# FFN split-weight and hidden-activation tiles moved to per-slot tags with staggered start offsets, plus a spacer tile in the constant pool and early declarations in the shared SBUF pool `xs`

A Trainium2 kernel in Tile, reviewed for correctness before it was run.

## The reference

~~~python
import jax, jax.numpy as jnp
from jax import lax
import numpy as np
D_MODEL = 2048
BATCH = 1
SEQ = 256
DEPTH = 2
N_EVEN = (DEPTH + 1) // 2
N_ODD = DEPTH // 2
NORM_EPS = 1e-6
CONV_DIM = D_MODEL // 2
CONV_WIDTH = 3
RWKV_DIM = D_MODEL // 2
RWKV_HEAD = 64
RWKV_HEADS = RWKV_DIM // RWKV_HEAD
W_LORA = 64
A_LORA = 64
G_LORA = 160
GN_EPS = 64e-5
RWKV_IN = 3 * RWKV_DIM + W_LORA + A_LORA + G_LORA
EVEN_IN = 3 * CONV_DIM + RWKV_IN
EVEN_OUT = CONV_DIM + RWKV_DIM
POOL_WINDOWS = (2, 4, 8, 16)
POOL_GROUP = D_MODEL // 16
POOL_DIM = len(POOL_WINDOWS) * POOL_GROUP
MLA_HEADS = 12
Q_LORA = 512
KV_LORA = 512
QK_NOPE = 128
QK_ROPE = 64
V_HEAD = 128
ROPE_THETA = 10000.0
ATTN_BLOCK = 128
ODD_IN = POOL_DIM + Q_LORA + KV_LORA + QK_ROPE
ODD_OUT = POOL_DIM + MLA_HEADS * V_HEAD
D_FF = ((8 * D_MODEL + 3 * 256 - 1) // (3 * 256)) * 256
kernel_name = 'hybrid_conv_rwkv7_pool_mla_trunk'
def rms_norm(x, g):
    xf = x.astype(jnp.float32)
    y = xf * lax.rsqrt(jnp.mean(xf * xf, axis=-1, keepdims=True) + NORM_EPS)
    return (y * g.astype(jnp.float32)).astype(x.dtype)
def shift_seq(u, n):
    return jnp.pad(u, ((0, 0), (n, 0), (0, 0)))[:, :u.shape[1]]
def short_conv_mixer(p, conv_w):
    b_gate, c_gate, h = jnp.split(p, 3, axis=-1)
    u = c_gate * h
    y = conv_w[:, 2] * u + conv_w[:, 1] * shift_seq(u, 1) + conv_w[:, 0] * shift_seq(u, 2)
    return b_gate * y
def wkv7_scan(r, decay, k, v, kk, a):
    bsz, _, nh, n = r.shape
    def step(state, inp):
        r_t, w_t, k_t, v_t, kk_t, a_t = inp
        sa = jnp.einsum('bhvk,bhk->bhv', state, -kk_t)
        state = (state * w_t[:, :, None, :]
                 + sa[..., None] * (kk_t * a_t)[:, :, None, :]
                 + v_t[..., None] * k_t[:, :, None, :])
        y_t = jnp.einsum('bhvk,bhk->bhv', state, r_t)
        return state, y_t
    xs = tuple(jnp.moveaxis(t, 1, 0) for t in (r, decay, k, v, kk, a))
    init = jnp.zeros((bsz, nh, n, n), jnp.float32)
    _, ys = lax.scan(step, init, xs)
    return jnp.moveaxis(ys, 0, 1)
def rwkv7_mixer(p, mu, w0, w2, a0, a2, g2, k_k, k_a, r_k, ln_w, ln_b):
    bsz, s = p.shape[:2]
    p = p.astype(jnp.float32)
    p = p + (shift_seq(p, 1) - p) * mu
    r, k, v, xw, xa, xg = jnp.split(
        p, [RWKV_DIM, 2 * RWKV_DIM, 3 * RWKV_DIM, 3 * RWKV_DIM + W_LORA,
            3 * RWKV_DIM + W_LORA + A_LORA], axis=-1)
    w = -jax.nn.softplus(-(w0 + jnp.tanh(xw) @ w2)) - 0.5
    a = jax.nn.sigmoid(a0 + xa @ a2)
    g = jax.nn.sigmoid(xg) @ g2
    hs = lambda t: t.reshape(bsz, s, RWKV_HEADS, RWKV_HEAD)
    kk = hs(k * k_k)
    kk = kk / jnp.maximum(jnp.linalg.norm(kk, axis=-1, keepdims=True), 1e-12)
    k = k * (1.0 + (a - 1.0) * k_a)
    r, k, v, a, w = hs(r), hs(k), hs(v), hs(a), hs(w)
    decay = jnp.exp(-jnp.exp(w))
    y = wkv7_scan(r, decay, k, v, kk, a)
    mean = jnp.mean(y, axis=-1, keepdims=True)
    var = jnp.mean(jnp.square(y - mean), axis=-1, keepdims=True)
    y = ((y - mean) * lax.rsqrt(var + GN_EPS)).reshape(bsz, s, RWKV_DIM) * ln_w + ln_b
    bonus = jnp.sum(r * k * r_k, axis=-1, keepdims=True) * v
    y = y + bonus.reshape(bsz, s, RWKV_DIM)
    return y * g
def pool_mixer(u, pool_w, pool_scale):
    bsz, s = u.shape[:2]
    uf = u.astype(jnp.float32)
    cs = jnp.cumsum(uf, axis=1)
    pos = jnp.arange(s)
    diffs = []
    for gi, win in enumerate(POOL_WINDOWS):
        sl = slice(gi * POOL_GROUP, (gi + 1) * POOL_GROUP)
        c = cs[..., sl]
        count = jnp.minimum(pos + 1, win).astype(jnp.float32)[None, :, None]
        diffs.append((c - shift_seq(c, win)) / count - uf[..., sl])
    d = jnp.stack(diffs, axis=2)
    y = jnp.einsum('bsgi,gio->bsgo', d, pool_w).reshape(bsz, s, POOL_DIM)
    return y * pool_scale
def rope_tables(positions):
    inv = 1.0 / (ROPE_THETA ** (jnp.arange(0, QK_ROPE, 2, dtype=jnp.float32) / QK_ROPE))
    ang = positions.astype(jnp.float32)[..., None] * inv
    return jnp.cos(ang), jnp.sin(ang)
def apply_rope(t, cos, sin):
    t = t.astype(jnp.float32)
    t1, t2 = jnp.split(t, 2, axis=-1)
    c, s = cos[:, :, None, :], sin[:, :, None, :]
    return jnp.concatenate([t1 * c - t2 * s, t1 * s + t2 * c], axis=-1)
def mla_mixer(q_lat, kv_lat, k_pe, q_norm, w_uq, kv_norm, w_ukv, cos, sin):
    bsz, s = q_lat.shape[:2]
    q = (rms_norm(q_lat, q_norm) @ w_uq).reshape(bsz, s, MLA_HEADS, QK_NOPE + QK_ROPE)
    kv = (rms_norm(kv_lat, kv_norm) @ w_ukv).reshape(bsz, s, MLA_HEADS, QK_NOPE + V_HEAD)
    q_nope = q[..., :QK_NOPE].astype(jnp.float32)
    q_pe = apply_rope(q[..., QK_NOPE:], cos, sin)
    k_nope = kv[..., :QK_NOPE].astype(jnp.float32)
    v = kv[..., QK_NOPE:].astype(jnp.float32)
    k_pe = apply_rope(k_pe[:, :, None, :], cos, sin)[:, :, 0]
    scale = (QK_NOPE + QK_ROPE) ** -0.5
    outs = []
    for i in range(s // ATTN_BLOCK):
        s0, e = i * ATTN_BLOCK, (i + 1) * ATTN_BLOCK
        sc = (jnp.einsum('bqhd,bkhd->bhqk', q_nope[:, s0:e], k_nope[:, :e])
              + jnp.einsum('bqhr,bkr->bhqk', q_pe[:, s0:e], k_pe[:, :e])) * scale
        mask = (s0 + jnp.arange(ATTN_BLOCK))[:, None] >= jnp.arange(e)[None, :]
        pr = jax.nn.softmax(jnp.where(mask, sc, -1e30), axis=-1)
        outs.append(jnp.einsum('bhqk,bkhd->bqhd', pr, v[:, :e]))
    o = jnp.concatenate(outs, axis=1)
    return o.reshape(bsz, s, MLA_HEADS * V_HEAD)
def swiglu(x, wg, wu, wd):
    return (jax.nn.silu(x @ wg) * (x @ wu)) @ wd
def setup_inputs(seed: int = 0) -> dict:
    key = jax.random.key(seed)
    ks = iter(jax.random.split(key, 40))
    nrm = lambda shape, fan_in: jax.random.normal(next(ks), shape, jnp.float32) * (fan_in ** -0.5)
    gain = lambda shape: 1.0 + 0.02 * jax.random.normal(next(ks), shape, jnp.float32)
    x = jax.random.normal(next(ks), (BATCH, SEQ, D_MODEL), jnp.float32)
    offs = jax.random.randint(next(ks), (BATCH, 1), 0, 1024, dtype=jnp.int32)
    positions = (offs + jnp.arange(SEQ, dtype=jnp.int32)[None, :]).astype(jnp.int32)
    return {
        'x': x,
        'positions': positions,
        'ev_norm': gain((N_EVEN, D_MODEL)),
        'ev_w_in': nrm((N_EVEN, D_MODEL, EVEN_IN), D_MODEL),
        'ev_conv_w': nrm((N_EVEN, CONV_DIM, CONV_WIDTH), CONV_WIDTH),
        'ev_mu': jax.random.uniform(next(ks), (N_EVEN, RWKV_IN), jnp.float32),
        'ev_w0': jax.random.uniform(next(ks), (N_EVEN, RWKV_DIM), jnp.float32, -6.5, -1.5),
        'ev_w2': nrm((N_EVEN, W_LORA, RWKV_DIM), W_LORA),
        'ev_a0': 0.1 * jax.random.normal(next(ks), (N_EVEN, RWKV_DIM), jnp.float32),
        'ev_a2': nrm((N_EVEN, A_LORA, RWKV_DIM), A_LORA),
        'ev_g2': nrm((N_EVEN, G_LORA, RWKV_DIM), G_LORA),
        'ev_k_k': 0.85 + 0.05 * jax.random.normal(next(ks), (N_EVEN, RWKV_DIM), jnp.float32),
        'ev_k_a': 1.0 + 0.05 * jax.random.normal(next(ks), (N_EVEN, RWKV_DIM), jnp.float32),
        'ev_r_k': 0.1 * jax.random.normal(next(ks), (N_EVEN, RWKV_HEADS, RWKV_HEAD), jnp.float32),
        'ev_ln_w': gain((N_EVEN, RWKV_DIM)),
        'ev_ln_b': 0.02 * jax.random.normal(next(ks), (N_EVEN, RWKV_DIM), jnp.float32),
        'ev_w_out': nrm((N_EVEN, EVEN_OUT, D_MODEL), EVEN_OUT),
        'od_norm': gain((N_ODD, D_MODEL)),
        'od_w_in': nrm((N_ODD, D_MODEL, ODD_IN), D_MODEL),
        'od_pool_w': nrm((N_ODD, len(POOL_WINDOWS), POOL_GROUP, POOL_GROUP), POOL_GROUP),
        'od_pool_scale': 0.5 + 0.1 * jax.random.normal(next(ks), (N_ODD, POOL_DIM), jnp.float32),
        'od_q_norm': gain((N_ODD, Q_LORA)),
        'od_w_uq': nrm((N_ODD, Q_LORA, MLA_HEADS * (QK_NOPE + QK_ROPE)), Q_LORA),
        'od_kv_norm': gain((N_ODD, KV_LORA)),
        'od_w_ukv': nrm((N_ODD, KV_LORA, MLA_HEADS * (QK_NOPE + V_HEAD)), KV_LORA),
        'od_w_out': nrm((N_ODD, ODD_OUT, D_MODEL), ODD_OUT),
        'ffn_norm': gain((DEPTH, D_MODEL)),
        'ffn_w_gate': nrm((DEPTH, D_MODEL, D_FF), D_MODEL),
        'ffn_w_up': nrm((DEPTH, D_MODEL, D_FF), D_MODEL),
        'ffn_w_down': nrm((DEPTH, D_FF, D_MODEL), D_FF),
        'final_norm': gain((D_MODEL,)),
    }
def reference(x, positions, ev_norm, ev_w_in, ev_conv_w, ev_mu, ev_w0, ev_w2, ev_a0, ev_a2,
              ev_g2, ev_k_k, ev_k_a, ev_r_k, ev_ln_w, ev_ln_b, ev_w_out, od_norm, od_w_in,
              od_pool_w, od_pool_scale, od_q_norm, od_w_uq, od_kv_norm, od_w_ukv, od_w_out,
              ffn_norm, ffn_w_gate, ffn_w_up, ffn_w_down, final_norm):
    dt = x.dtype
    cos, sin = rope_tables(positions)
    h = x
    for layer in range(DEPTH):
        j = layer // 2
        if layer % 2 == 0:
            p = rms_norm(h, ev_norm[j]) @ ev_w_in[j]
            ya = short_conv_mixer(p[..., :3 * CONV_DIM], ev_conv_w[j])
            yb = rwkv7_mixer(p[..., 3 * CONV_DIM:], ev_mu[j], ev_w0[j], ev_w2[j], ev_a0[j],
                             ev_a2[j], ev_g2[j], ev_k_k[j], ev_k_a[j], ev_r_k[j],
                             ev_ln_w[j], ev_ln_b[j])
            mix = jnp.concatenate([ya.astype(dt), yb.astype(dt)], axis=-1)
            h = h + mix @ ev_w_out[j]
        else:
            p = rms_norm(h, od_norm[j]) @ od_w_in[j]
            o1 = POOL_DIM
            o2 = o1 + Q_LORA
            o3 = o2 + KV_LORA
            yc = pool_mixer(p[..., :o1], od_pool_w[j], od_pool_scale[j])
            yd = mla_mixer(p[..., o1:o2], p[..., o2:o3], p[..., o3:], od_q_norm[j],
                           od_w_uq[j], od_kv_norm[j], od_w_ukv[j], cos, sin)
            mix = jnp.concatenate([yc.astype(dt), yd.astype(dt)], axis=-1)
            h = h + mix @ od_w_out[j]
        h = h + swiglu(rms_norm(h, ffn_norm[layer]), ffn_w_gate[layer], ffn_w_up[layer],
                       ffn_w_down[layer])
    return rms_norm(h, final_norm)
_drawn_inputs = setup_inputs
def setup_inputs(seed=0):
    import zlib
    import numpy as np
    out = dict(_drawn_inputs(seed))
    spreads = {}
    factors = {'ev_w2': 3.799,
     'ev_a0': 3.843,
     'ev_k_k': 3.753,
     'ev_k_a': 2.951,
     'ev_ln_w': 8.0,
     'ev_ln_b': 7.576,
     'od_norm': 8.0,
     'od_q_norm': 8.0,
     'od_kv_norm': 8.0,
     'ffn_norm': 3.361,
     'final_norm': 2.767}
    for name, (base, spread) in spreads.items():
        noise = np.random.default_rng([zlib.crc32(name.encode()), seed]).standard_normal(out[name].shape)
        drawn = base * np.exp(spread * noise) if base else spread * noise
        out[name] = __import__('jax').numpy.asarray(drawn.astype(out[name].dtype))
    for name, factor in factors.items():
        out[name] = (out[name] * factor).astype(out[name].dtype)
    return out
~~~

## The kernel before

This version passed the check below.

Parts that the change does not touch are left out, as marked.

~~~python
import math
import numpy as np
import concourse.bacc as bacc
import concourse.bass as bass
import concourse.tile as tile
from concourse import mybir
from concourse.bass_utils import run_bass_kernel_spmd
F32 = mybir.dt.float32
F32R = mybir.dt.float32r
I32 = mybir.dt.int32
AF = mybir.ActivationFunctionType
ALU = mybir.AluOpType
AX = mybir.AxisListType
PSUM = bass.MemoryType.PSUM
P = 128
T = 256
D = 2048
KT = D // P
DFF = 5632
NFB = DFF // 512
NORM_EPS = 1e-6
GN_EPS = 64e-5
KAPPA = math.exp(-0.5)
HEADS = 12
SCALE = (128 + 64) ** -0.5
WINDOWS = (2, 4, 8, 16)
WBUFS = 4
WARM = 10
HALVES = ((0, 6), (6, NFB))
XPOS, APOS, SPOS = [(0, 1), (1, 0), (1, 2)], [(2, 0), (2, 1)], 1
GAPS = dict(
    dn=6, mod=2, sol=2, dt=11, mrg0=1, mrg=2, h1=1, h2=1, h3=1, post=1, p1=3, p2=4, p3=1, odd=4, st=4, gn=5,
)
EVEN_ORDER = (("rkv", 0, 4), ("conv", 0, 3), ("rkv", 4, 8), ("conv", 3, 8))
PK = {}
_o = 0
for _n, _w in (
    ("g_ev", 16), ("g_ff0", 16), ("g_od", 16), ("g_ff1", 16), ("mu", 27), ("w0", 8), ("a0", 8),
    ("k_k", 8), ("k_a", 8), ("r_k", 8), ("ln_w", 8), ("ln_b", 8), ("conv", 24), ("q_norm", 4),
    ("kv_norm", 4), ("pscale", 4), ("inv", 1), ("pcnt", 64),
):
    PK[_n] = (_o, _o + _w)
    _o += _w
NPK = _o
class Trunk:
    def __init__(self, tc, a):
        self.tc, self.nc, self.a = tc, tc.nc, a
    def mm(self, out, lhsT, rhs, start, stop):
        return self.nc.tensor.matmul(out, lhsT, rhs, start=start, stop=stop)
    def pk(self, name, j=0, n=1):
        o = PK[name][0] + j
        return self.pkt[:, o : o + n]
    def ps(self, tag="sm"):
        return self.psum.tile([P, 512], F32, tag=tag, name=tag, bufs=4)
    def load_next(self):
        if not self.blocks:
            return
        src = self.blocks[0]
        w = self.wp.tile([P, 1024], F32, tag="w", name="w", bufs=WBUFS)
        o = self.half * 1024
        if isinstance(src, list):
            for i in range(2):
                self.nc.sync.dma_start(
                    out=w[:, i * 512 : i * 512 + 512], in_=src[2 * self.half + i]
                )
            end = self.half
        else:
            self.nc.sync.dma_start(out=w, in_=src[:, o : o + 1024])
            end = o + 1024 == src.shape[-1]
        self.loaded.append((w, 0))
        self.half = 0 if end else 1
        if end:
            self.blocks.pop(0)
    def split_next(self):
        nc = self.nc
        w, i = self.loaded.pop(0)
        if i == 0:
            self.loaded.insert(0, (w, 1))
        sl = slice(i * 512, i * 512 + 512)
        hi = self.wp.tile([P, 512], F32R, tag="wh", name="wh", bufs=6)
        lo = self.wp.tile([P, 512], F32R, tag="wl", name="wl", bufs=6)
        nc.scalar.activation(hi, w[:, sl], AF.Copy)
        nc.vector.tensor_tensor(out=lo, in0=w[:, sl], in1=hi.bitcast(F32), op=ALU.subtract)
        self.pend.append((hi, lo))
        if i == 1:
            self.load_next()
    def fill(self):
        while len(self.pend) <= self.ahead and self.loaded:
            self.split_next()
    def quarter(self):
        self.fill()
        self.tick()
        return self.pend.pop(0)
    def later(self, n, fn):
        self.delayed.append([n, fn])
    def tick(self):
        for d in self.delayed:
            d[0] -= 1
        while self.delayed and self.delayed[0][0] <= 0:
            self.delayed.pop(0)[1]()
        self.wait -= 1
        while self.lane and self.wait <= 0:
            self.step()
    def step(self):
        n = next(self.lane[0], None)
        if n is None:
            self.lane.pop(0)
        else:
            self.wait = n
    def flush(self):
        while self.delayed:
            self.delayed.pop(0)[1]()
    def drain(self, gen=None):
        while self.lane and (gen is None or any(g is gen for g in self.lane)):
            self.step()
    def xtiles(self):
        xh = [self.xs.tile([P, 4, T], F32R, tag="xh", name="xh") for _ in range(4)]
        xl = [self.xs.tile([P, 4, T], F32R, tag="xl", name="xl") for _ in range(4)]
        return [(xh[k // 4][:, k % 4], xl[k // 4][:, k % 4]) for k in range(16)]
    def split(self, dst, src, scale=None):
        nc = self.nc
        hi, lo = dst
        if scale is None:
            nc.scalar.activation(hi, src, AF.Copy)
            nc.vector.tensor_tensor(out=lo, in0=src, in1=hi.bitcast(F32), op=ALU.subtract)
        else:
            nc.scalar.activation(hi, src, AF.Copy, scale=scale)
            nc.vector.scalar_tensor_tensor(
                out=lo, in0=src, scalar=scale, in1=hi.bitcast(F32),
                op0=ALU.mult, op1=ALU.subtract,
            )
    def gemm_wt(self, X, n=4, tag="mm"):
        out = self.ps(tag)[:, :T]
        for i in range(n):
            hi, lo = self.quarter()
            for j in range(4):
                kt, sl = 4 * i + j, slice(j * P, j * P + P)
                xh, xl = X[kt]
                self.mm(out, hi[:, sl], xh, kt == 0, False)
                self.mm(out, hi[:, sl], xl, False, False)
                self.mm(out, lo[:, sl], xh, False, kt == 4 * n - 1)
        return out
    def gemm_tok(self, X, kcs, out=None, stop=True):
        new = out is None
        out = out or [self.ps("mm"), self.ps("mm")]
        kts = [4 * kc + j for kc in kcs for j in range(4)]
        for i, kt in enumerate(kts):
            hi, lo = self.quarter()
            xh, xl = X[kt]
            for t in range(2):
                ts = slice(t * P, t * P + P)
                self.mm(out[t], xh[:, ts], hi, new and i == 0, False)
                self.mm(out[t], xl[:, ts], hi, False, False)
            for t in range(2):
                ts = slice(t * P, t * P + P)
                self.mm(out[t], xh[:, ts], lo, False, stop and i == len(kts) - 1)
        return out
    def transpose_nb(self, X, gname, nb):
        nc = self.nc
        for kt in range(4 * nb, 4 * nb + 4, 2):
            pt = self.ps()
            for j in range(2):
                for t in range(2):
                    nc.tensor.transpose(
                        pt[:, j * T + t * P : j * T + t * P + P],
                        self.h[:, t, (kt + j) * P : (kt + j + 1) * P],
                        self.ident,
                    )
            for j in range(2):
                self.split(X[kt + j], pt[:, j * T : (j + 1) * T], self.pk(gname, kt + j))
    def sumsq(self, ssq, t, nb):
        nc = self.nc
        junk = self.tp.tile([P, 512], F32, tag="junk", name="junk", bufs=1)
        nc.scalar.activation(
            junk, self.h[:, t, nb * 512 : nb * 512 + 512], AF.Square,
            accum_out=ssq[:, t, nb : nb + 1],
        )
    def rstd_tok(self, ssq):
        nc = self.nc
        r = self.xs.tile([P, 2], F32, tag="rstd", name="rstd", bufs=2)
        nc.vector.tensor_reduce(out=r, in_=ssq, axis=AX.X, op=ALU.add)
        nc.vector.tensor_scalar(
            out=r, in0=r, scalar1=1.0 / D, scalar2=NORM_EPS, op0=ALU.mult, op1=ALU.add
        )
        nc.gpsimd.tensor_tensor(out=r, in0=r, in1=self.mhalf[:, 0:2], op=ALU.pow)
        return r
    def add_h(self, ps, nb, ssq=None):
        nc = self.nc
        for t in range(2):
            hs = self.h[:, t, nb * 512 : nb * 512 + 512]
            nc.vector.tensor_tensor(out=hs, in0=ps[t], in1=hs, op=ALU.add)
            if ssq is not None:
                self.sumsq(ssq, t, nb)
    def finish(self, ps, nb, ssq, X, gname):
        self.add_h(ps, nb, ssq)
        self.later(3, lambda: self.transpose_nb(X, gname, nb))
    def out_proj(self, M, n0, before, gname):
        pool = self.xs
        for nb in (2, 3):
            for kc in range(n0):
                before(kc)
            self.add_h(self.gemm_tok(M, range(n0)), nb)
        held = []
        for nb in (0, 1):
            for kc in range(3):
                before(kc)
            held.append(self.gemm_tok(M, range(3), stop=False))
        before(3)
        ssq = pool.tile([P, 2, 4], F32, tag="ssq", name="ssq", bufs=2)
        X = self.xtiles()
        for nb in range(4):
            ps = self.gemm_tok(M, (3,), held[nb]) if nb < 2 else self.gemm_tok(M, range(n0, 4))
            self.finish(ps, nb, ssq, X, gname)
        return X, ssq
    def order(self):
        a, b = self.a, []
        for i in range(4):
            b.append([a["e_in"][n][:, i * 512 : i * 512 + 512] for n in range(4)])
        b += [a["e_in"][n] for n in range(4, 51)]
        def out(w, n0):
            r = [w[nb, kc] for nb in (2, 3) for kc in range(n0)]
            r += [w[nb, kc] for nb in (0, 1) for kc in range(3)]
            r += [w[nb, 3] for nb in (0, 1)]
            return r + [w[nb, kc] for nb in (2, 3) for kc in range(n0, 4)]
        def ffn(l):
            r = []
            for b0, b1 in HALVES:
                for n in range(b0, b1):
                    r += [a["f_gate"][l, n, kc] for kc in range(4)]
                    r += [a["f_up"][l, n, kc] for kc in range(4)]
                r += [a["f_down"][l, nb, kc] for nb in range(4) for kc in range(b0, b1)]
            return r
        b += out(a["e_out"], 3) + ffn(0)
        b += [a["o_in"][n] for n in range(13)]
        b += [a["w_v"][0], a["w_qp0"], a["w_kn"][0], a["w_qn"][0]]
        b += [a["w_kn"][1], a["w_qn"][1], a["w_v"][1], a["w_qp1"]]
        b += [a["w_kn"][2], a["w_qn"][2], a["w_v"][2]]
        return b + out(a["o_out"], 2) + ffn(1)
    def build(self):
        tc, nc, a = self.tc, self.nc, self.a
        self.ahead, self.half = 3, 0
        self.blocks, self.loaded, self.pend = self.order(), [], []
        self.delayed, self.lane, self.wait = [], [], 0
        with (
            tc.tile_pool(name="const", bufs=1) as cp,
            tc.tile_pool(name="xs", bufs=4) as self.xs,
            tc.tile_pool(name="wp", bufs=2) as self.wp,
            tc.tile_pool(name="psum", bufs=4, space=PSUM) as self.psum,
            tc.tile_pool(name="dram", bufs=2, space=bass.MemoryType.DRAM) as self.dp,
        ):
            self.ident = cp.tile([P, P], F32, name="ident")
            self.ones = cp.tile([P, P], F32, name="ones")
            self.pkt = cp.tile([P, NPK], F32, name="pkt")
            self.mhalf = cp.tile([P, 16], F32, name="mhalf")
            self.cos = cp.tile([P, T], F32, name="cos")
            self.sin = cp.tile([P, T], F32, name="sin")
            self.h = cp.tile([P, 2, D], F32, name="h")
            nc.vector.memset(self.mhalf, -0.5)
            nc.vector.memset(self.ones, 1.0)
            nc.scalar.dma_start(out=self.pkt, in_=a["pk"])
            nc.scalar.activation(self.cos[:, 0:16], self.mhalf, AF.Copy)
            with tc.tile_pool(name="even", bufs=1) as self.tp:
                X, ssq = self.even_mix()
            with tc.tile_pool(name="ff0", bufs=1) as self.tp:
                X, ssq = self.ffn(X, ssq, "g_od", self.rope_tables)
                rs = self.rstd_tok(ssq)
            with tc.tile_pool(name="odd", bufs=1) as self.tp:
                X, ssq = self.odd_mix(X, rs)
            with tc.tile_pool(name="ff1", bufs=1) as self.tp:
                self.fn = self.tp.tile([P, D], F32, tag="fn", name="fn")
                nc.gpsimd.dma_start(out=self.fn, in_=a["final_norm"].partition_broadcast(P))
                self.ffn(X, ssq, None)
    def last(self, HX, kcs, ssq):
        nc, a, V = self.nc, self.a, self.nc.vector
        late = 5
        kts = range(4 * kcs)
        out = [self.ps("mm"), self.ps("mm")]
        rest = []
        sm = self.tp.tile([P, 2, 2], F32, tag="sm", name="sm")
        V.tensor_reduce(out=sm[:, :, 0], in_=ssq[:, :, 0:3], axis=AX.X, op=ALU.add)
        V.tensor_scalar(
            out=sm[:, :, 0], in0=sm[:, :, 0], scalar1=D * NORM_EPS, scalar2=None, op0=ALU.add
        )
        for kt in kts:
            hi, lo = self.quarter()
            xh, xl = HX[kt]
            for t in range(2):
                ts = slice(t * P, t * P + P)
                part = [(xh[:, ts], hi), (xl[:, ts], hi), (xh[:, ts], lo)]
                if t and kt >= len(kts) - late:
                    rest += part
                    continue
                for j, (l, r) in enumerate(part):
                    self.mm(out[t], l, r, kt == 0 and j == 0, kt == kts[-1] and j == 2)
        for j, (l, r) in enumerate(rest):
            self.mm(out[1], l, r, False, j == len(rest) - 1)
        ov = a["out"].rearrange("(t p) d -> p t d", p=P)
        cs = lambda nb: slice(nb * 512, nb * 512 + 512)
        for t in range(2):
            rs = sm[:, t, 1:2]
            V.tensor_tensor(
                out=self.h[:, t, cs(3)], in0=out[t], in1=self.h[:, t, cs(3)], op=ALU.add
            )
            self.sumsq(ssq, t, 3)
            V.tensor_scalar(
                out=rs, in0=ssq[:, t, 3:4], scalar1=sm[:, t, 0:1], scalar2=1.0 / D,
                op0=ALU.add, op1=ALU.mult,
            )
            nc.gpsimd.tensor_tensor(out=rs, in0=rs, in1=self.mhalf[:, 0:1], op=ALU.pow)
            o = self.tp.tile([P, D], F32, tag="o", name="o", bufs=2)
            for nb in (1, 2):
                nc.scalar.activation(o[:, cs(nb)], self.h[:, t, cs(nb)], AF.Copy, scale=rs)
                nc.scalar.dma_start(out=ov[:, t, cs(nb)], in_=o[:, cs(nb)])
            V.tensor_scalar(
                out=o[:, cs(0)], in0=self.h[:, t, cs(0)], scalar1=rs, scalar2=None, op0=ALU.mult
            )
            nc.sync.dma_start(out=ov[:, t, cs(0)], in_=o[:, cs(0)])
            V.scalar_tensor_tensor(
                out=o[:, cs(3)], in0=self.h[:, t, cs(3)], scalar=rs, in1=self.fn[:, cs(3)],
                op0=ALU.mult, op1=ALU.mult,
            )
            nc.sync.dma_start(out=ov[:, t, cs(3)], in_=o[:, cs(3)])
    def sums_tok(self, out, xs, w):
        n = w.shape[-1]
        for t in range(2):
            for j, x in enumerate(xs):
                self.mm(
                    out[:, t * n : t * n + n], x[:, t * P : t * P + P], w,
                    j == 0, j == len(xs) - 1,
                )
    def rsqrt(self, out, ps, scale, eps):
        n = out.shape[-1]
        self.nc.vector.tensor_scalar(
            out=out, in0=ps, scalar1=scale, scalar2=eps, op0=ALU.mult, op1=ALU.add
        )
        self.nc.gpsimd.tensor_tensor(out=out, in0=out, in1=self.mhalf[:, 0:n], op=ALU.pow)
    def row_bcast(self, rb, rs):
        nc = self.nc
        ps = self.ps()
        for t in range(2):
            dg = self.xs.tile([P, P], F32, tag="dg", name="dg", bufs=2)
            nc.scalar.activation(dg, self.ident, AF.Copy, scale=rs[:, t : t + 1])
            self.mm(ps[:, t * P : t * P + P], self.ones, dg, True, True)
        nc.scalar.activation(rb, ps[:, :T], AF.Copy)
    def ffn(self, X, ssq, gname, between=None):
        nc = self.nc
        rs = self.rstd_tok(ssq)
        new_ssq = self.xs.tile([P, 2, 4], F32, tag="ssq", name="ssq", bufs=2)
        for half, (b0, b1) in enumerate(HALVES):
            HX = []
            if half and between:
                between()
            for b in range(b0, b1):
                pg = self.gemm_tok(X, range(4))
                sg, ac = [], []
                for t in range(2):
                    s = self.tp.tile([P, 512], F32, tag="sg", name="sg", bufs=2)
                    nc.scalar.activation(s, pg[t], AF.Silu, scale=rs[:, t : t + 1])
                    sg.append(s)
                pu = self.gemm_tok(X, range(4))
                for t in range(2):
                    s = self.tp.tile([P, 512], F32, tag="ac", name="ac", bufs=2)
                    nc.vector.scalar_tensor_tensor(
                        out=s, in0=pu[t], scalar=rs[:, t : t + 1], in1=sg[t],
                        op0=ALU.mult, op1=ALU.mult,
                    )
                    ac.append(s)
                hh = self.tp.tile([P, 4, T], F32R, tag="hh", name="hh", bufs=6)
                hl = self.tp.tile([P, 4, T], F32R, tag="hl", name="hl", bufs=6)
                HX += [(hh[:, j], hl[:, j]) for j in range(4)]
                def turn(ac=ac, hh=hh, hl=hl):
                    for j in range(0, 4, 2):
                        pt = self.ps()
                        for i in range(2):
                            for t in range(2):
                                nc.tensor.transpose(
                                    pt[:, i * T + t * P : i * T + t * P + P],
                                    ac[t][:, (j + i) * P : (j + i + 1) * P], self.ident,
                                )
                        self.split(
                            (hh[:, j : j + 2], hl[:, j : j + 2]),
                            pt.rearrange("p (a t) -> p a t", a=2),
                        )
                self.later(3, turn)
            X = self.xtiles() if half and gname else X
            for nb in range(4):
                if half and not gname and nb == 3:
                    self.last(HX, b1 - b0, new_ssq)
                    break
                ps = self.gemm_tok(HX, range(b1 - b0))
                if not half:
                    self.add_h(ps, nb)
                elif gname:
                    self.finish(ps, nb, new_ssq, X, gname)
                else:
                    self.add_h(ps, nb, new_ssq)
                    hs = self.h[:, :, nb * 512 : nb * 512 + 512]
                    fs = self.fn[:, nb * 512 : nb * 512 + 512]
                    nc.vector.tensor_tensor(
                        out=hs, in0=hs, in1=fs.unsqueeze(1).to_broadcast([P, 2, 512]),
                        op=ALU.mult,
                    )
        return X, new_ssq
    def even_mix(self):
        nc, a, tp = self.nc, self.a, self.tp
        V, S = nc.vector, nc.scalar
        ch = lambda t_: t_.rearrange("p (c t) -> p c t", c=4)
        def ta(name):
            return tp.tile([P, T], F32, tag="ta", name=name, bufs=14)
        X = self.xtiles()
        xr = tp.tile([P, KT, T], F32, tag="G", name="xr")
        for g, n in ((0, 2), (2, 2), (4, 4), (8, 4), (12, 4)):
            nc.sync.dma_start(out=xr[:, g : g + n], in_=a["xT"][:, g : g + n, :])
            if g == 12:
                nc.sync.dma_start(out=self.ident, in_=a["ident"])
            if g in (2, 4):
                self.load_next()
                self.load_next()
        cst = tp.tile([P, 516], F32, name="cst")
        gmask, blk, smask = cst[:, 0:128], cst[:, 128:256], cst[:, 256:516]
        rb = tp.tile([P, T], F32, name="rb0")
        rb2 = tp.tile([P, T], F32, name="rb2")
        rs0 = tp.tile([P, 2], F32, name="rs0")
        xt = [tp.tile([P, D], F32, tag=t_, name="xt") for t_ in ("UV", "BKt")]
        def split_x(g):
            for kt in range(4 * g, 4 * g + 4):
                self.split(X[kt], xr[:, kt], self.pk("g_ev", kt))
        def load_x(t):
            nc.sync.dma_start(out=xt[t], in_=a["x"][t * P : t * P + P, :])
        def sums(t):
            S.activation(xt[t], xt[t], AF.Square, accum_out=rs0[:, t : t + 1])
            if t == 1:
                self.rsqrt(rs0, rs0, 1.0 / D, NORM_EPS)
        def rows():
            self.row_bcast(rb, rs0)
            V.tensor_tensor(out=rb2, in0=rb, in1=rb, op=ALU.mult)
        hv0, hv1 = self.h[:, 0], self.h[:, 1]
        wl = hv0[:, 0:1024]
        BKs = [
            hv1[:, i * 512 : i * 512 + 512].rearrange("p (c a t) -> p c a t", c=4, a=2)
            for i in range(2)
        ]
        conv_u = hv0[:, 1024 : 1024 + T + 2]
        conv_y = [hv0[:, 1288 + i * T : 1288 + i * T + T] for i in range(2)]
        pps = [hv1[:, 1024 + 260 * i : 1024 + 260 * i + T + 1] for i in range(3)]
        nc.gpsimd.memset(conv_u[:, 0:2], 0.0)
        hb = tp.tile([P, 16], F32, name="hb")
        V.tensor_scalar(
            out=hb, in0=self.pk("w0", 0, 16), scalar1=0.5, scalar2=None, op0=ALU.mult
        )
        omu = tp.tile([P, 27], F32, name="omu")
        V.tensor_scalar(
            out=omu, in0=self.pk("mu", 0, 27), scalar1=-1.0, scalar2=1.0,
            op0=ALU.mult, op1=ALU.add,
        )
        vps = [tp.tile([P, T + 64], F32, name=f"vp{i}") for i in range(4)]
        sgs = [tp.tile([P, 4, 65], F32, name=f"sgp{i}") for i in range(2)]
        for t_ in pps:
            nc.gpsimd.memset(t_[:, 0:1], 0.0)
        for t_ in sgs:
            nc.gpsimd.memset(t_[:, :, 0:1], 0.0)
        st = tp.tile([P, 4, 64], F32, name="st")
        lor = tp.tile([P, T], F32, name="lor")
        sg0 = tp.tile([P, T], F32, name="sg0")
        sg1 = tp.tile([P, T], F32, name="sg1")
        mix = [tp.tile([P, 4, T], F32, name=f"mix{i}") for i in range(4)]
        def lerp(ps, out, mi):
            pp = pps[mi % 3]
            V.tensor_tensor(out=pp[:, 1:], in0=ps, in1=rb, op=ALU.mult)
            S.activation(out, pp[:, 1:], AF.Copy, scale=omu[:, mi : mi + 1])
            V.scalar_tensor_tensor(
                out=out, in0=pp[:, 0:T], scalar=self.pk("mu", mi), in1=out,
                op0=ALU.mult, op1=ALU.add,
            )
        rkv = {}
        def first_tiles():
# ... lines 477 to 482 left out
            for g in range(4):
                for n in range(4):
                    hi, lo = self.quarter()
                    if (g, n) in XPOS:
                        split_x(1 + XPOS.index((g, n)))
                    if (g, n) in APOS:
                        load_x(APOS.index((g, n)))
                    for j in range(4):
                        kt, sl = 4 * g + j, slice(j * P, j * P + P)
                        xh, xl = X[kt]
                        self.mm(outs[n], hi[:, sl], xh, kt == 0, False)
                        self.mm(outs[n], hi[:, sl], xl, False, False)
                        self.mm(outs[n], lo[:, sl], xh, False, kt == KT - 1)
            self.later(SPOS, lambda: sums(0))
            self.later(SPOS + 1, lambda: sums(1))
# ... lines 498 to 544 left out
        def open_group(grp):
            g = {}
            g["g2"] = tp.tile([P, 2, 512], F32, tag="g2w", name="g2w")
            g["G"] = tp.tile([P, 8, 4, P], F32, tag="G", name="G")
            g["TT"] = tp.tile([P, 4, 4, 64], F32, tag="TT", name="TT")
            g["UV"] = tp.tile([P, 2, 4, 4, 64], F32, tag="UV", name="UV")
            g["BKt"] = tp.tile([P, 4, 4, P], F32, tag="BKt", name="BKt")
            g["bv"] = tp.tile([P, 4, T], F32, tag="bv", name="bv")
            g["pend"] = tp.tile([P, 4, 4], F32, tag="pend", name="pend", bufs=2)
            g["DG"] = tp.tile([P, 16, 32], F32, tag="DG", name="DG")
# ... lines 555 to 557 left out
        def prep_a(ti):
# ... lines 559 to 561 left out
            pl = self.ps()
            self.mm(pl[:, 0:T], wl[0:64, cs], lor[0:64], True, True)
            pa = self.ps()
            self.mm(pa[:, 0:T], wl[64:128, cs], lor[64:128], True, True)
            sq = ta("sq")
            S.activation(sq, k, AF.Square, scale=self.pk("k_k", ti))
# ... lines 568 to 583 left out
            cum = tp.tile([P, 4, 65], F32, tag="cum", name="cum", bufs=2)
# ... lines 585 to 589 left out
            E = tp.tile([P, 4, 65], F32, tag="E", name="E", bufs=2)
# ... lines 591 to 593 left out
            kn = tp.tile([P, 4], F32, tag="kn", name="kn", bufs=2)
# ... lines 595 to 600 left out
        def prep_b(ti):
            grp, i = ti // 4, ti % 4
            g = open_group(grp) if i == 0 else groups[grp]
            G, TT, UV, BKt, bv = (g[n] for n in ("G", "TT", "UV", "BKt", "bv"))
            r, k, v = rkv[ti]
# ... lines 606 to 623 left out
            ZR = tp.tile([P, 4, 2, 64], F32, tag="ZR", name="ZR", bufs=4)
            BK = BKs[i % 2]
# ... lines 626 to 638 left out
            )
            for hh in range(2):
                hs = slice(hh * 64, hh * 64 + 64)
                V.tensor_tensor(out=BK[hs, :, hh], in0=ch(kk)[hs], in1=ch(Ei)[hs], op=ALU.mult)
                V.tensor_tensor(
                    out=BK[hs, :, 1 - hh], in0=ch(av)[hs], in1=ch(Ei)[hs], op=ALU.mult
                )
            V.scalar_tensor_tensor(
# ... lines 647 to 654 left out
            S.activation(BKt[:, i], pb.rearrange("p (c n) -> p c n", c=4), AF.Copy)
            for hh in range(2):
                bs, ks = slice(hh * 64, hh * 64 + 64), slice(64 - hh * 64, 128 - hh * 64)
                hd = 2 * i + hh
                pg = self.ps()
                for c in range(4):
# ... lines 661 to 668 left out
                for q in range(2):
                    r_ = slice(hh * 64 + q * 32, hh * 64 + q * 32 + 32)
                    S.activation(
                        g["DG"][r_, 4 * i : 4 * i + 4], G[r_, hd, :, q * 32 : q * 32 + 32],
# ... lines 673 to 680 left out
        def recur(grp):
# ... lines 682 to 685 left out
            dN = self.dp.tile([16, P, 32], F32, tag="dN", name="dN")
            dT = self.dp.tile([16, P, 32], F32, tag="dT", name="dT")
            nc.sync.dma_start(out=dN.rearrange("u p t -> p u t"), in_=g["DG"])
            Nb = tp.tile([P, 32, 32], F32, tag="solA", name="Nb")
            Tb = tp.tile([P, 16, 32], F32, tag="solB", name="Tb")
# ... lines 691 to 703 left out
            for m in range(31):
                w, r_ = 31 - m, m // 2 + 1
                ou = tp.tile([P, 136], F32, tag="ou", name="ou", bufs=1)[:, : r_ * w]
# ... lines 707 to 721 left out
            TD = tp.tile([P, 16, 32], F32, tag="DG", name="TD")
# ... lines 723 to 725 left out
            Tt = tp.tile([P, 16, 32], F32, tag="solB", name="Tt")
            W1 = tp.tile([P, 16, 32], F32, tag="solA", name="W1")
            p1, p2 = self.ps(), self.ps()
            half = lambda b: (slice(b, b + 32), slice(b + 32, b + 64))
            for b in (0, 64):
                r1, r2 = half(b)
                V.transpose(out=Tt[r1], in_=TD[r1])
                S.activation(Tv[r1, :, 0:32], TD[r1], AF.Copy)
                S.activation(Tv[r2, :, 32:64], TD[r2], AF.Copy)
            yield GAPS['mrg0']
            for b in (0, 64):
                r1, r2 = half(b)
                for q in range(16):
                    gs = slice(q * 32, q * 32 + 32)
# ... lines 740 to 742 left out
            for b in (0, 64):
                r1, r2 = half(b)
                for q in range(16):
                    gs = slice(q * 32, q * 32 + 32)
# ... lines 747 to 753 left out
            for c in range(4):
                px = self.ps()
                for hd in range(8):
                    i, b = hd // 2, (hd % 2) * 64
                    o = px[b : b + 64, i * 64 : i * 64 + 64]
                    ks = slice(0, P) if c else slice(64 - b, 128 - b)
                    self.mm(o, G[ks, hd, c, 0:64], UV[ks, hd % 2, c, i], True, True)
                Xs = tp.tile([P, 4, 64], F32, tag="Xs", name="Xs", bufs=2)
# ... lines 762 to 817 left out
            gn = tp.tile([P, 16], F32, tag="gn", name="gn")
# ... lines 819 to 843 left out
        self.wait = GAPS['st']
        nc.sync.dma_start(out=wl, in_=a["lora"])
        nc.sync.dma_start(out=cst, in_=a["cst_e"])
        rec = [recur(0), recur(1)]
# ... lines 848 to 866 left out
        M = self.xtiles()
# ... lines 868 to 881 left out
    def rope_tables(self):
        nc, tp, a = self.nc, self.tp, self.a
        V = nc.vector
        n_ = [0]
        def tr():
            n_[0] += 1
            return tp.tile([P, T], F32, tag="tr", name=f"tr{n_[0]}", bufs=8)
        MAGIC = 1.5 * 2.0**23
# ... lines 890 to 910 left out
        C = pieces(two_pi, (10, 22, 34))
# ... lines 912 to 916 left out
        def mulmod(k, m):
            n = rnd(k, m / two_pi)
            M_ = pieces(m, (10, 22, 34))
# ... lines 920 to 926 left out
        pi_ = tp.tile([P, T], I32, tag="posi", name="posi")
# ... lines 928 to 958 left out
    def odd_mix(self, X, rs):
        nc, a, tp = self.nc, self.a, self.tp
        V, S = nc.vector, nc.scalar
        cst = tp.tile([P, 512], F32, name="cst_o")
        nc.gpsimd.dma_start(out=cst, in_=a["cst_o"])
        perm, cmask = cst[:, 0:128], cst[:, 128:512]
        pw = tp.tile([P, 4, P], F32, name="pw")
        nc.gpsimd.dma_start(out=pw, in_=a["pool_w"])
        rb = tp.tile([P, T], F32, name="rb")
        self.later(4, lambda: self.row_bcast(rb, rs))
        lat, rows = [], []
        rlat = [tp.tile([P, 2], F32, name=f"rlat{i}") for i in range(2)]
        rkt = rlat[1]
        def lat_tile(li, i, ps, sqs):
            xx = tp.tile([P, T], F32, tag="lx", name="lx", bufs=3)
            V.tensor_tensor(out=xx, in0=ps, in1=rb, op=ALU.mult)
            sq = tp.tile([P, T], F32, tag="lq", name="lq", bufs=5)
# ... lines 976 to 985 left out
        for li in range(2):
            hi = tp.tile([P, 4, T], F32R, tag=f"lh{li}", name=f"lh{li}")
            lo = tp.tile([P, 4, T], F32R, tag=f"ll{li}", name=f"ll{li}")
            lat.append([(hi[:, i], lo[:, i]) for i in range(4)])
            rows.append(tp.tile([P, T], F32, tag=f"row{li}", name=f"row{li}"))
            sqs = []
# ... lines 992 to 995 left out
        def rope(dst, x):
            pr = self.ps()
            self.mm(pr[:, :T], perm, x, True, True)
            t = tp.tile([P, T], F32, tag="rt", name="rt", bufs=2)
# ... lines 1000 to 1002 left out
        kpe = tp.tile([P, T], F32, name="kpe")
        def rotate(dst, ps, row):
            x = tp.tile([P, T], F32, tag="rx", name="rx", bufs=4)
# ... lines 1006 to 1008 left out
        up = tp.tile([P, 4, 16 + T], F32, name="up")
# ... lines 1010 to 1012 left out
        M = self.xtiles()
        kn = tp.tile([P, HEADS, T], F32, name="kn")
        qn = tp.tile([P, HEADS, T], F32, name="qn")
        qp = tp.tile([P, HEADS // 2, T], F32, name="qp")
        vt = tp.tile([P, 2, HEADS * P], F32, name="vt")
# ... lines 1018 to 1034 left out
        def pool():
            for gi, win in enumerate(WINDOWS):
                u = up[:, gi]
                s, w = u, 1
                while w < win:
                    s2 = tp.tile([P, 16 + T], F32, tag="pws", name="pws", bufs=2)
# ... lines 1041 to 1045 left out
                d = tp.tile([P, T], F32, tag="pd", name="pd", bufs=2)
# ... lines 1047 to 1061 left out
        def scores(h):
# ... lines 1063 to 1071 left out
            sc = tp.tile([P, 384], F32, tag="sc", name="sc", bufs=3)
            V.tensor_tensor(out=sc, in0=ps[:, :384], in1=cmask, op=ALU.add)
            mx = tp.tile([P, 4], F32, tag="mx", name="mx", bufs=3)
# ... lines 1075 to 1097 left out
        def turn2(h):
# ... lines 1099 to 1104 left out
            pT = tp.tile([P, 384], F32, tag="pT", name="pT", bufs=3)
            S.activation(pT, pt[:, :384], AF.Copy)
            pT_[h] = pT
        def values_of(h):
# ... lines 1109 to 1115 left out
            made.add(h)
        def slots(b, gap):
            for h in range(4 * b, 4 * b + (4 if b < 2 else 6)):
                if 0 <= h - 1 < HEADS:
                    turn(h - 1)
                if h < HEADS:
                    scores(h)
                yield gap - 2
                if 0 <= h - 1 < HEADS:
                    turn2(h - 1)
                yield 2
                if 0 <= h - 1 < HEADS:
                    values_of(h - 1)
        gap = GAPS['odd']
        values(0)
        rotated(0, 4)
        keys(0)
        queries(0)
        self.lane.append(slots(0, gap))
        self.lane.append(pool())
        keys(1)
        queries(1)
        values(1)
        self.lane.append(slots(1, gap))
        rotated(4, 6)
        keys(2)
        queries(2)
        values(2)
        self.lane.append(slots(2, gap))
        def before(kc):
            need = {0: "pool", 1: 3, 2: 7, 3: 11}[kc]
# ... lines 1147 to 1151 left out
def _wt(w):
    K, N = w.shape
    return w.reshape(K // P, P, N // P, P).transpose(2, 1, 0, 3).reshape(N // P, P, K)
def _tok(w):
    K, N = w.shape
# ... lines 1157 to 1161 left out
def layout(i):
# ... lines 1163 to 1172 left out
    for kind, i0, i1 in EVEN_ORDER:
        for i_ in range(i0, i1):
            if kind == "rkv":
                cols += [r0 + i_ * P, k0 + i_ * P, v0 + i_ * P]
            else:
                cols += [cc + i_ * P, chh + i_ * P, cb + i_ * P]
    a["e_in"] = np.concatenate([_wt(wi[:, c : c + P]) for c in cols])
# ... lines 1180 to 1200 left out
    put("inv", np.tile(inv.astype(np.float32), 4)[:, None])
# ... lines 1202 to 1238 left out
    def groups(w):
        t_ = _wt(w)
        n = t_.shape[0]
        return [
            t_[b : b + 4].transpose(1, 0, 2).reshape(P, -1) for b in range(0, n, 4)
# ... lines 1244 to 1254 left out
def build_program(arrays):
    nc = bacc.Bacc("TRN2", target_bir_lowering=False, num_devices=1)
    aps = {
        n: nc.dram_tensor(n, v.shape, mybir.dt.from_np(v.dtype), kind="ExternalInput").ap()
        for n, v in arrays.items()
    }
    aps["out"] = nc.dram_tensor("out", (T, D), F32, kind="ExternalOutput").ap()
# ... lines 1262 to 1270 left out
~~~

## The change

The change controls where the FFN's matmul operands sit in SBUF. During each FFN the high and low halves of the split weights come from the phase pool, in six separately tagged slots, each used at its own start offset. The hidden-activation pairs get one tag and one offset per block in the same way. A spacer tile and early declarations of three small tags fix the layout of the pools in front, while the arithmetic stays as it was.

~~~diff
--- before.py
+++ after.py
@@ -24,8 +24,10 @@
 HEADS = 12
 SCALE = (128 + 64) ** -0.5
 WINDOWS = (2, 4, 8, 16)
 WBUFS = 4
+HI_AT, LO_AT = (0, 4, 8, 16, 32, 64), (64, 32, 16, 8, 4, 0)
+HH_AT, HL_AT = (0, 8, 16, 32, 64, 4), (32, 16, 0, 64, 8, 24)
 WARM = 10
 HALVES = ((0, 6), (6, NFB))
 XPOS, APOS, SPOS = [(0, 1), (1, 0), (1, 2)], [(2, 0), (2, 1)], 1
 GAPS = dict(
@@ -76,10 +78,17 @@
         w, i = self.loaded.pop(0)
         if i == 0:
             self.loaded.insert(0, (w, 1))
         sl = slice(i * 512, i * 512 + 512)
-        hi = self.wp.tile([P, 512], F32R, tag="wh", name="wh", bufs=6)
-        lo = self.wp.tile([P, 512], F32R, tag="wl", name="wl", bufs=6)
+        if self.own > 0:
+            k = self.own % 6
+            oh, ol = HI_AT[k], LO_AT[k]
+            hi = self.tp.tile([P, 576], F32R, tag=f"fh{k}", name="fh")[:, oh : oh + 512]
+            lo = self.tp.tile([P, 576], F32R, tag=f"fl{k}", name="fl")[:, ol : ol + 512]
+        else:
+            hi = self.wp.tile([P, 512], F32R, tag="wh", name="wh", bufs=6)
+            lo = self.wp.tile([P, 512], F32R, tag="wl", name="wl", bufs=6)
+        self.own -= 1
         nc.scalar.activation(hi, w[:, sl], AF.Copy)
         nc.vector.tensor_tensor(out=lo, in0=w[:, sl], in1=hi.bitcast(F32), op=ALU.subtract)
         self.pend.append((hi, lo))
         if i == 1:
@@ -237,9 +246,9 @@
         b += [a["w_kn"][2], a["w_qn"][2], a["w_v"][2]]
         return b + out(a["o_out"], 2) + ffn(1)
     def build(self):
         tc, nc, a = self.tc, self.nc, self.a
-        self.ahead, self.half = 3, 0
+        self.ahead, self.half, self.own = 3, 0, 0
         self.blocks, self.loaded, self.pend = self.order(), [], []
         self.delayed, self.lane, self.wait = [], [], 0
         with (
             tc.tile_pool(name="const", bufs=1) as cp,
@@ -254,8 +263,11 @@
             self.mhalf = cp.tile([P, 16], F32, name="mhalf")
             self.cos = cp.tile([P, T], F32, name="cos")
             self.sin = cp.tile([P, T], F32, name="sin")
             self.h = cp.tile([P, 2, D], F32, name="h")
+            cp.tile([P, 56], F32, name="gap")
+            for tag, shape in (("dg", [P, P]), ("ssq", [P, 2, 4]), ("rstd", [P, 2])):
+                self.xs.tile(shape, F32, tag=tag, name=tag, bufs=2)
             nc.vector.memset(self.mhalf, -0.5)
             nc.vector.memset(self.ones, 1.0)
             nc.scalar.dma_start(out=self.pkt, in_=a["pk"])
             nc.scalar.activation(self.cos[:, 0:16], self.mhalf, AF.Copy)
@@ -344,8 +356,9 @@
         nc.scalar.activation(rb, ps[:, :T], AF.Copy)
     def ffn(self, X, ssq, gname, between=None):
         nc = self.nc
         rs = self.rstd_tok(ssq)
+        self.own = 516
         new_ssq = self.xs.tile([P, 2, 4], F32, tag="ssq", name="ssq", bufs=2)
         for half, (b0, b1) in enumerate(HALVES):
             HX = []
             if half and between:
@@ -364,10 +377,14 @@
                         out=s, in0=pu[t], scalar=rs[:, t : t + 1], in1=sg[t],
                         op0=ALU.mult, op1=ALU.mult,
                     )
                     ac.append(s)
-                hh = self.tp.tile([P, 4, T], F32R, tag="hh", name="hh", bufs=6)
-                hl = self.tp.tile([P, 4, T], F32R, tag="hl", name="hl", bufs=6)
+                hh, hl = (
+                    self.tp.tile([P, 4 * T + 64], F32R, tag=f"{n}{b - b0}", name=n)[
+                        :, at[b - b0] : at[b - b0] + 4 * T
+                    ].rearrange("p (a t) -> p a t", a=4)
+                    for n, at in (("hh", HH_AT), ("hl", HL_AT))
+                )
                 HX += [(hh[:, j], hl[:, j]) for j in range(4)]
                 def turn(ac=ac, hh=hh, hl=hl):
                     for j in range(0, 4, 2):
                         pt = self.ps()
~~~

## The check

The check is the build for the chip, then a run in the instruction-level simulator with its race detector on. The run must end, and the outputs must be finite and agree with the reference within bounds. The ways it can end:

A. it passes
B. a data race: two accesses to the same memory (SBUF, PSUM or DRAM) that nothing orders, a PSUM bank conflict among them
C. a semaphore race: a wait that different increments can meet, or an increment or clear that is not ordered with a wait and can change what the wait sees
D. deadlock or hang: instructions wait on each other for ever, whether the build finds the cycle, the simulator stops, or the run times out
E. NaN or inf turns up in an output or on the way
F. wrong values: finite, but they differ from the reference by more than the check allows
G. a read of memory that was never written or still holds another tile's data, or an access out of bounds
H. the build refuses the kernel: no space, an operand or instruction that the hardware rules do not allow, or a check of the builder such as low-precision accumulation
I. the chip stops the program with an error

## The review, before the run

**SBUF space, the largest risk.** The Trainium skill's SBUF page gives about 208 KiB usable per partition, or 212,992 bytes. The counts below round each tile up to 32 bytes.

- The constant pool is 20,512 bytes, or 20,736 with `gap` (224 bytes).
- `xs` is 33,920 bytes. The early `dg`, `ssq` and `rstd` calls repeat the shapes and `bufs=2` used later, so they add nothing.
- `wp` is 40,960 bytes. The shared total is 95,616.
- In `ff1`, `fn` is 8,192, the `fh`/`fl` tags 12 × 2,304 = 27,648 and the `hh`/`hl` tags 12 × 4,352 = 52,224. `sg` and `ac` take 8,192, `junk` 2,048, `o` 16,384 and `sm` 32. The sum is 114,720, for a total of 210,336. It fits.
- `ff0` replaces `fn`, `sm` and `o` with `tr` and `posi`, for about 195,000 in total. It fits.
- The even phase grows only by `gap`, but it is the tightest. The visible tiles come to about 116,960, so the total is about 212,576. A few hundred bytes remain. Scratch placed inside `self.h` confirms that this phase is packed. This place deserves the least trust, because the margin is small and some lines are not shown.

**Lifetime of the phase-pool weight tiles.** A tile from `self.tp` is safest consumed before its pool closes.

- One FFN calls `quarter()` 11 × 32 + 4 × 44 = 528 times.
- With `ahead` at 3, three pairs are already split on entry. Split s is therefore consumed at quarter s + 3.
- `self.own = 516` sends splits 1 to 516 to `self.tp`; the last of them is consumed at quarter 519.
- In `ff0`, splits 517 to 528 use `wp`. The three pairs that cross into the odd phase are 526 to 528, so none lives in the closing pool.
- `own` ends at −12 in `ff0` and starts at 0 in the even phase. The other phases therefore always take the `wp` branch.

**Slot reuse and deadlock.** Each `fh{k}` and `fl{k}` tag has one slot because the pool has `bufs=1`. `k = self.own % 6` cycles through six, which matches the old depth. The split made at quarter j needs the slot read at quarter j − 3, whose matmuls precede it in code order. No cycle exists.

**Deferred matmuls in `last`.** `rest` holds the last five quarters, 524 to 528, which use splits 521 to 525. All are in `wp`, which has six slots. Split 525 reuses the slot of split 519, read at quarter 522 (`kt` 13), before the deferral begins at `kt` 15. This is safe.

**Hidden activations.** The index `b - b0` runs 0 to 5, then 0 to 4. The second half rewrites `hh0` after the first half's down projection, whose matmuls are already recorded as readers. The old six-deep rotation reused slots at the same distance. `turn` binds `hh` and `hl` as defaults, so each delayed call keeps its own pair.

**Bounds and uninitialised bytes.** The largest offset is 64: 64 + 512 = 576 and 64 + 1024 = 1088, exactly the tile widths. Writes and reads use the same slice, so the unwritten margins are never read.

**Alignment and views.** Every offset is a multiple of 4 floats, or 16 bytes, which satisfies the element-size start rule. Slicing a fresh tile already occurs in `self.ps(tag)[:, :T]`. `bitcast` on a slice already occurs in `split`, and `rearrange` on a slice in `BKs`. The generator that builds `hh, hl` is unpacked at once, so its loop variables are current.

**Tiles never accessed.** `gap` and the three early tiles are never written, so they take no slot at run time and have no reader. For `ssq`, `rstd` and `dg`, the distance between real tiles of a tag is unchanged. A builder objection to an unused tile is possible but unlikely.

**Everything else.** PSUM use, accumulation flags, DMA queues and the high/low arithmetic are untouched. Values should match the previous version.

Chances: A 88%, B 1%, C 0.5%, D 2.5%, E 0.5%, F 1%, G 1.5%, H 4.5%, I 0.5%.

Forecast: A.

## The result

The version passed the check. It also gave the right result on a Trainium2 chip.

## Which parts matter

Each of these was run through the same check:

- the change without its part at lines 80 to 81 (from `hi = self.wp.tile([P, 512], F32R, tag="wh", name="wh", bufs=6)`) of the kernel before: passed the check
- the change without its part at lines 258 to 258 (from `nc.vector.memset(self.mhalf, -0.5)`) of the kernel before: passed the check
- the change without its part at lines 368 to 369 (from `hh = self.tp.tile([P, 4, T], F32R, tag="hh", name="hh", bufs=6)`) of the kernel before: passed the check

## Why

The change moves FFN operands to other SBUF addresses and leaves the arithmetic alone. It can fail through a tile's lifetime, slot reuse, slice bounds or space.

**Lifetime across the pool close.** One FFN makes 11 × 32 + 4 × 44 = 528 calls of `quarter()`. `while len(self.pend) <= self.ahead` with `ahead` at 3 keeps three split pairs waiting between calls, so the split made in quarter s is consumed in quarter s + 3. `self.own = 516` puts splits 1 to 516 in the phase pool, and the last of these is consumed in quarter 519. In `ff0`, splits 526 to 528 are consumed in the odd phase, after the `ff0` pool has closed. They come from `self.wp`, which stays open. A count of 526 or more would have put a pair that is still to be read in the closing pool (not run). After `ff0` the counter is at −12 and keeps falling. In the even phase it starts at 0, so `if self.own > 0` holds only inside an FFN.

**Slot reuse of the weight tiles.** `k = self.own % 6` walks through six one-slot tags, and 516 is 86 full rounds. Split j takes the slot of split j − 6, which quarter j − 3 read earlier in code order. That is the same depth as the old `bufs=6`. The single tag that fixed the order of all first writes is gone, but each matmul still depends on its own tile, and each tag is still filled in code order.

**The deferred matmuls in `last`.** The final block runs quarters 509 to 528. With `late = 5`, the second token half of quarters 524 to 528 is held back in `rest`, and these use splits 521 to 525. All of those are in `wp`. Split 525 is the last one made. It takes the slot of split 519, which quarter 522 reads before the deferral starts. With `late` at 7, the deferred readers of split 519 would stand after the write of split 525 in code order (not run).

**Hidden activations.** `b - b0` runs 0 to 5 and then 0 to 4. Block 6 rewrites `hh0` and `hl0` only after every down-projection matmul of the first half has been recorded as a reader. The old rotation of six over eleven blocks gave the same pairing.

**Bounds and alignment.** The largest offset is 64, and 64 + 512 = 576 and 64 + 4 · 256 = 1088 are exactly the tile widths. An offset of 68 would have run past the tile (not run). Writer and readers use the same sliced view, so the unwritten margins are never read. All offsets are multiples of 16 bytes, which satisfies the element-size rule for start addresses in the Trainium skill's SBUF page.

**Space.** The three shared SBUF pools take 95,616 bytes per partition. `ff1` adds about 114,720, for 210,336 out of about 212,992. The visible even-phase tiles bring that phase to about 212,576, which leaves a few hundred bytes. Another 512-byte spacer would not have fitted by this count (not run). The build accepted the version, so any tiles declared in left-out lines fit as well.

**Tiles that are never written.** `gap` and the early `dg`, `ssq` and `rstd` tiles are declared without a write or a reader. The full version passed with them, so the builder accepts this.

**What the runs with a part left out show.** Three runs passed: one without the weight-tile part, one without the spacer and early declarations, and one without the hidden-activation part. None of these parts is therefore needed to make up for another one. The evidence does not settle whether the placement changes speed, nor how many bytes really remain in the even phase.

## On a chip

The version also gave the right result on a Trainium2 chip, so its values there are settled by the result. Whether the staggered starts change the time is open: the SBUF page's alignment measurements concern legality and timed nothing, and no timing is shown here.

## The review in hindsight

The forecast was right. The deciding step was the count for the closing pool: "Split s is therefore consumed at quarter s + 3", which puts the last phase-pool pair at quarter 519 and leaves the three pairs that cross into the odd phase in `wp`. The work on `rest`, down to split 525 reusing the slot of split 519, closed the place where six slots might have been too few.

The review gave H its largest share after A, on the thin even-phase margin and on the unused tiles. The build settled both. One small looseness remains: it charged 224 bytes for `gap` and also said that unwritten tiles "take no slot at run time", without separating reserved pool space from a slot handed out. The careful side of that was used in the sum, so the forecast did not suffer.

## What to carry to other kernels

When tiles move from a long-lived pool to a phase pool under a prefetch, count the prefetch depth and check that the last tile from the phase pool is consumed before that pool closes. When one rotating tag becomes several one-slot tags, check that the reuse distance is unchanged, and look for deferred readers that stretch it. For staggered starts, add the largest offset to the used length and compare it with the tile width, then recount the space of every phase.
